# A change to a kernel

A Trainium2 kernel in raw Bass. Each change is traced through the code before it is run; then its result is given, and at the end why.

## The inputs

From the reference program:

~~~python
D_MODEL = 1024
BATCH = 1
SEQ = 256
DEPTH = 1
N_HEADS_ATTN = 8
HEAD_DIM = 64
ROPE_DIM = HEAD_DIM // 4
ROPE_THETA = 500000.0
N_HEADS_IDX = 8
IDX_DIM = 64
TOPK_MAX = 256
Q_BLOCK = 128
N_POOL_GROUPS = 4
POOL_GROUP_DIM = 64
POOL_WINDOWS = (2, 4, 8, 16)
N_MEM = 256
N_HEADS_MEM = 4
N_BRANCHES = 3
N_EXPERTS = 32
TOP_K = 4
D_EXPERT = D_MODEL
SWIGLU_ALPHA = 1.702
SWIGLU_LIMIT = 7.0
MOE_BLOCK = 128
EPS = 1e-6
ATTN_W = N_HEADS_ATTN * HEAD_DIM
POOL_W = N_POOL_GROUPS * POOL_GROUP_DIM
MEM_W = N_HEADS_MEM * HEAD_DIM
IDXQ_W = N_HEADS_IDX * IDX_DIM
IN_SPLITS = (ATTN_W, ATTN_W, ATTN_W, IDXQ_W, IDX_DIM, N_HEADS_IDX, POOL_W, MEM_W)
IN_W = sum(IN_SPLITS)
kernel_name = "hybrid_dsa_pool_memory_moe_block"
_drawn_inputs = setup_inputs
def setup_inputs(seed: int = 0) -> dict:
    key = jax.random.key(seed)
    ks = jax.random.split(key, 24)
    f32 = jnp.float32
    L = DEPTH
    def nrm(k, shape, fan_in):
        return jax.random.normal(k, shape, f32) * (fan_in ** -0.5)
    def gain(k, shape):
        return 1.0 + 0.05 * jax.random.normal(k, shape, f32)
    def bias(k, shape, s=0.02):
        return s * jax.random.normal(k, shape, f32)
    return {
        "x": jax.random.normal(ks[0], (BATCH, SEQ, D_MODEL), f32),
        "mem": jax.random.normal(ks[1], (BATCH, N_MEM, D_MODEL), f32),
        "norm_mix_g": gain(ks[2], (L, D_MODEL)),
        "w_in": nrm(ks[3], (L, D_MODEL, IN_W), D_MODEL),
        "w_gate": nrm(ks[4], (L, D_MODEL, N_BRANCHES * D_MODEL), D_MODEL),
        "b_gate": bias(ks[5], (L, N_BRANCHES * D_MODEL)),
        "w_proj_attn": nrm(ks[6], (L, ATTN_W, D_MODEL), ATTN_W),
        "w_proj_pool": nrm(ks[7], (L, POOL_W, D_MODEL), POOL_W),
        "w_proj_mem": nrm(ks[8], (L, MEM_W, D_MODEL), MEM_W),
        "pool_w_group": nrm(ks[9], (L, N_POOL_GROUPS, POOL_GROUP_DIM, POOL_GROUP_DIM), POOL_GROUP_DIM),
        "pool_scale": gain(ks[10], (L, POOL_W)),
        "mem_norm_g": gain(ks[11], (L, D_MODEL)),
        "w_mem_kv": nrm(ks[12], (L, D_MODEL, 2 * MEM_W), D_MODEL),
        "w_out": nrm(ks[13], (L, D_MODEL, D_MODEL), D_MODEL),
        "norm_ffn_g": gain(ks[14], (L, D_MODEL)),
        "w_router": nrm(ks[15], (L, D_MODEL, N_EXPERTS), D_MODEL),
        "b_router": bias(ks[16], (L, N_EXPERTS), 0.01),
        "w_up": nrm(ks[17], (L, N_EXPERTS, D_MODEL, 2 * D_EXPERT), D_MODEL),
        "b_up": bias(ks[18], (L, N_EXPERTS, 2 * D_EXPERT)),
        "w_down": nrm(ks[19], (L, N_EXPERTS, D_EXPERT, D_MODEL), D_EXPERT),
        "b_down": bias(ks[20], (L, N_EXPERTS, D_MODEL)),
        "norm_final_g": gain(ks[21], (D_MODEL,)),
    }
def setup_inputs(seed=0):
    import zlib
    import numpy as np
    out = dict(_drawn_inputs(seed))
    spreads = {}
    factors = {'b_gate': 3.714, 'mem_norm_g': 3.436, 'b_up': 5.587, 'b_down': 6.378}
    for name, (base, spread) in spreads.items():
        noise = np.random.default_rng([zlib.crc32(name.encode()), seed]).standard_normal(out[name].shape)
        drawn = base * np.exp(spread * noise) if base else spread * noise
        out[name] = __import__('jax').numpy.asarray(drawn.astype(out[name].dtype))
    for name, factor in factors.items():
        out[name] = (out[name] * factor).astype(out[name].dtype)
    return out
~~~

## The kernel

This version passes the check below. Parts that the changes do not touch are left out, as marked.

~~~python
from contextlib import ExitStack
import concourse.bass as bass
from concourse import mybir
F32 = mybir.dt.float32
BF16 = mybir.dt.bfloat16
F32R = mybir.dt.float32r
I32 = mybir.dt.int32
ALU = mybir.AluOpType
ACT = mybir.ActivationFunctionType
AX = mybir.AxisListType
P = 128
S = 256
B = S // P
D = 1024
KC = D // P
M = 256
HEADS = 8
IHEADS = 8
MHEADS = 4
MPAIRS = MHEADS // 2
PAIRS = (MHEADS + HEADS) // 2
HD = 64
ROPE = 16
HALF = ROPE // 2
TOPK = S // 4
G = 4
NE = 32
TOP = 4
FE = 1024
EPS = 1e-6
ALPHA = 1.702
LIMIT = 7.0
SLOTS = 64
MAX_ROUNDS = S // SLOTS
BIG = 3.0e38
TAKEN = -3.4e38
UNSEL = -1.0e30
C_Q, C_K, C_V, C_IQ, C_IK, C_IW, C_U, C_QM = 0, 512, 1024, 1536, 2048, 2112, 2120, 2376
IN_W = 2632
A_W = C_QM - C_IK
GB = 2 * KC + 2
N_CONST = 9
RING_SLOTS = 4
RS = 4096
FRONT = ["A", "IQ", "Q", "K", "V", "QM", "KV", "G0", "G1", "G2", "G3", "G4", "G5", "PA", "PPM", "O0", "O1"]
UP_W = 2 * FE
UP_CHUNKS = D // P
DOWN_W = 2 * D
DOWN_SLOTS = FE // P // 2
DOWN0 = UP_CHUNKS * UP_W
RING_W = DOWN0 + DOWN_SLOTS * DOWN_W
PIECE_W = 2 * UP_W
UP_PIECES = UP_CHUNKS // 2
DOWN_PIECES = DOWN_SLOTS // 2
PIECES = UP_PIECES + DOWN_PIECES
WSLOTS = 10
GROUP = 8
ROUND_SKIPS = ((), (5,), (), (8,), ())
SLOT_OF = [s for skips in ROUND_SKIPS for s in range(WSLOTS) if s not in skips]
USES = [SLOT_OF.count(s) for s in range(WSLOTS)]
USE_OF = [SLOT_OF[:m].count(s) for m, s in enumerate(SLOT_OF)]
PIECE_BEFORE = [max(n for n in range(-GROUP * PIECES, m) if SLOT_OF[n] == s) for m, s in enumerate(SLOT_OF)]
assert UP_W == DOWN_W and len(SLOT_OF) == GROUP * PIECES and NE % GROUP == 0 and SLOT_OF[:WSLOTS] == list(range(WSLOTS))
UNITS = [(name, "rows", j) for name in ("A", "IQ", "Q", "K", "V") for j in range(KC // 2)]
# ... lines 65 to 68 left out
XE_BANK, PUT_BANK, ACT_BANK, DOWN_BANK, XET_BANK = 2, 3, 4, 5, 6
BACK_BANKS = (4, 7, 3, 6)
UNIT_SLOTS = 3
UNIT_W = 1024
def psum_jobs():
    jobs = [("gains", "dve")]
    jobs += [(("xT", j), "dve") for j in range(4)]
    jobs += [(("A", b), "dve") for b in range(B)]
    jobs += [(("IQ", b), "act") for b in range(B)]
    jobs += [(("memT", j), "dve") for j in range(4)]
    jobs += [(("iqT", j), "act") for j in range(2)] + [("ikT", "act")]
    jobs += [(("Q", b), "act") for b in range(B)]
    jobs += [(("idx", h), "act") for h in range(IHEADS)]
    jobs += [("pool", "dve")]
    jobs += [(("K", b), "act") for b in range(B)] + [("mix", "dve")]
    jobs += [(("V", b), "act") for b in range(B)]
    jobs += [("qmT", "act"), ("kmT", "act"), ("vm", "act")]
    jobs += [(("qT", j), "act") for j in range(2)] + [(("kT", j), "act") for j in range(2)]
    jobs += [(("sc", n), "act") for n in range(2)]
    for m in range(PAIRS):
        jobs += [(("gate", 4 * m + i), "act") for i in range(2)]
        jobs += [(("pT", 2 * m + i), "act") for i in range(2)]
        if m + 1 < PAIRS:
            jobs += [(("sc", 2 * m + 2 + i), "act" if m + 1 < MPAIRS else "dve") for i in range(2)]
            jobs += [(("gate", 4 * m + 2 + i), "act") for i in range(2)] + [(("o", m), "dve")]
        else:
            jobs += [(("gate", 4 * m + 2), "act"), (("o", m), "dve"), (("gate", 4 * m + 3), "act")]
    for f in range(KC):
        jobs += [(("br", f, i), "dve") for i in range(3)]
    jobs += [(("out", 0, 0), "dve"), (("out", 0, 1), "dve"), (("out", 1, 0), "dve")]
    jobs += [(("x2T", 0, 0), "act"), (("x2T", 0, 1), "act"), (("out", 1, 1), "dve")]
    jobs += [(("x2T", 1, 0), "act"), (("x2T", 1, 1), "act"), ("logits", "dve")]
    jobs += [("pos", "dve"), ("total", "dve")]
    return jobs
JOBS = psum_jobs()
FILLED = {name: n + 1 for n, (name, _) in enumerate(JOBS)}
BANK = {name: n % 8 for n, (name, _) in enumerate(JOBS)}
OWNER = dict(JOBS)
EMPTIED = {}
for _o in ("act", "dve"):
    for _n, _name in enumerate([j for j, o in JOBS if o == _o]):
        EMPTIED[_name] = _n + 1
LAST_USE = {"KV": FILLED["vm"]}
LAST_USE |= {b: FILLED["out", B - 1, 1] for b in ("O0", "O1")}
LAST_SPLIT = {name: n + 1 for n, (name, _, _) in enumerate(UNITS)}
def unit_read(u):
    name, kind, j = UNITS[u]
    if kind == "rows":
        if j < KC // 2 - 1:
            return "unit_used", sum(1 for _, k, i in UNITS[:u + 1] if k == "rows" and i < KC // 2 - 1)
        return "bank_filled", FILLED[name, 1]
    if name == "QM":
        return ("bank_filled", FILLED["qmT"]) if j == 1 else ("unit_used", 5 * (KC // 2 - 1) + 1)
    return "bank_filled", FILLED["br", j, 2] if name == "P" else FILLED["gate", 4 * int(name[1]) + j]
def hybrid_layer_kernel(nc, x, mem, w_in, w_gate, w_proj_attn, w_proj_pool, w_proj_mem, gains, pool_w_group,
                        w_mem_kv, w_out, norm_ffn_g, w_router, b_router, w_up, b_up, w_down, b_down,
                        norm_final_g, ident_c, iota_c, before_c, causal_c, rope_c, pool_c, expert_c, out):
    ctx = ExitStack()
    with ctx:
        def sb(name, shape, dt=F32):
            return ctx.enter_context(nc.sbuf_tensor(name, shape, dt))
        def sem(name):
            return ctx.enter_context(nc.semaphore(name))
        ring_at = nc.sbuf_base + (-nc.sbuf_base) % 32
        ring = sb("ring", [P, RING_W])
        unit_hi = nc.alloc_sbuf_tensor_at("unit_hi", [P, UNIT_SLOTS, UNIT_W], F32R, offset=ring_at + 4 * DOWN0)
        unit_lo = nc.alloc_sbuf_tensor_at("unit_lo", [P, UNIT_SLOTS, UNIT_W], F32R,
                                          offset=ring_at + 4 * (DOWN0 + UNIT_SLOTS * UNIT_W))
        xT_lo = nc.alloc_sbuf_tensor_at("xT_lo", [P, KC, S], F32R, offset=ring_at + 4 * (DOWN0 + 2 * UNIT_SLOTS * UNIT_W))
        h_s = sb("h_s", [P, B, D])
        xn_at = nc.sbuf_base + (-nc.sbuf_base) % 32
        xn_area = sb("xn_area", [P, B, D])
        xn_parts = nc.alloc_sbuf_tensor_at("xn_parts", [P, 8, S], F32R, offset=xn_at)
        def at(name, shape, offset, dt=F32):
            return nc.alloc_sbuf_tensor_at(name, shape, dt, offset=offset)
        gm_at = nc.sbuf_base + (-nc.sbuf_base) % 32
        gm_area = sb("gm_area", [P, 3 * KC * S + B * D])
        gate_area = at("gate_area", [P, 3 * KC, S], gm_at)
        mem_at = gm_at + 4 * 3 * KC * S
        mem_s = at("mem_s", [P, B, D], mem_at)
        mem_parts = at("mem_parts", [P, 2, S], mem_at, F32R)
        qe_at = nc.sbuf_base + (-nc.sbuf_base) % 32
        qe_area = sb("qe_area", [P, PIECE_W])
        qk_area = at("qk_area", [P, 2 * HEADS // 2 * S], qe_at)
        xT_at = nc.sbuf_base + (-nc.sbuf_base) % 32
        xv_area = sb("xv_area", [P, PIECE_W])
        xT_area = at("xT_area", [P, KC * S], xT_at)
        xT_hi = at("xT_hi", [P, KC, S], xT_at, F32R)
        vp_area = at("vp_area", [P, 2 * HEADS * HD + 2 * B * S], xT_at + 4 * KC * S)
        memT_at = nc.sbuf_base + (-nc.sbuf_base) % 32
        my_area = sb("my_area", [P, KC * M + 6 * S + 2 * (P + S)])
        memT = at("memT", [P, KC, M], memT_at)
        memT_parts = at("memT_parts", [P, 8, S], memT_at, F32R)
        yT_at = memT_at + 4 * KC * M
        yl_area = at("yl_area", [P, 6 * S + 2 * (P + S)], yT_at)
        yT_parts = at("yT_parts", [P, 4, S], yT_at, F32R)
        ib_area = sb("ib_area", [P, S + 2 * (P + S)])
        misc = sb("misc", [P, 1536])
        pT_s = sb("pT_s", [P, 2, 2 * S])
        wg_s = sb("wg_s", [P, G // 2, HD])
        br_s = sb("br_s", [P, B, NE])
        ident = sb("ident", [P, P])
        iota = sb("iota", [P, P])
        before = sb("before", [P, P])
# ... lines 173 to 177 left out
        gate_b = sb("gate_b", [P, 3 * KC])
# ... lines 179 to 194 left out
        def view(area, start, *dims):
            n = 1
            for d in dims:
                n *= d
            flat = area[:].rearrange("p a b -> p (a b)") if len(area.shape) == 3 else area[:]
            flat = flat[:, start:start + n]
            if len(dims) == 2:
                return flat.rearrange("p (a b) -> p a b", a=dims[0])
            if len(dims) == 3:
                return flat.rearrange("p (a b c) -> p a b c", a=dims[0], b=dims[1])
            return flat
# ... lines 206 to 210 left out
        gates = gate_area
# ... lines 212 to 223 left out
        bias = view(ib_area, P + 2 * S, P + S)
# ... lines 225 to 227 left out
        merged = view(xT_area, 0, KC, S)
        u_s = view(misc, 0, B, G * HD)
        ik_s = view(misc, 512, B, 2 * HD)
        iw_s = view(misc, 768, B, IHEADS)
        graw = view(misc, 1024, P)[0:64]
        pooledT = view(pT_s, 0, G // 2, S)
        relu_s = lg_s
        mix_t = view(yl_area, 6 * S, 3, S)
        x2T = memT
        b_rows = view(mem_s, 0, 512 + 256)
        b_split = [view(mem_s, 768 + 384 * i, 384).bitcast(BF16) for i in range(3)]
        b_part = misc[:, :].bitcast(BF16)
        wr_s = view(yl_area, UP_W, KC, NE)
        gf_bc = view(ib_area, 0, D)
        g2_bc = view(vp_area, 0, D)
        glu = view(gate_area, 0, FE // 2)
        lin = view(gate_area, 512, FE // 2)
        sig = view(gate_area, 1024, FE // 2)
        act_s = view(gate_area, 1536, FE // 2)
        xeT = view(gate_area, 2048, KC // 2, P)
        actT = view(gate_area, 2560, KC // 2, P)
        sel_slot = view(gate_area, 3072, B, SLOTS)
        put = view(gate_area, 3200, B, P)
        putT = view(gate_area, 3456, B, P)
        hot = view(gate_area, 3712, SLOTS // 2).bitcast(BF16)
        wslot = [ring[:, n * PIECE_W:(n + 1) * PIECE_W] for n in range(PIECES)]
        wslot += [view(qe_area, 0, PIECE_W), view(gm_area, 4096, PIECE_W), view(xv_area, 0, PIECE_W),
                  view(my_area, 0, PIECE_W)]
        y_s = view(pT_s, 0, D // 2)
        xe_s = view(pT_s, D // 2, D // 2)
        fin = mem_s
        psum = ctx.enter_context(nc.psum_tensor("psum", [P, 8, 512], F32))
# ... lines 260 to 264 left out
        got_const = sem("got_const")
        got_late = sem("got_late")
        got_router = sem("got_router")
        got_bias = sem("got_bias")
        bias_split = sem("bias_split")
        got_block = [sem(f"got_block{i}") for i in range(RING_SLOTS)]
        got_piece = [sem(f"got_piece{i}") for i in range(WSLOTS)]
        bank_filled = sem("bank_filled")
        act_emptied = sem("act_emptied")
        dve_emptied = sem("dve_emptied")
        emptied = {"act": act_emptied, "dve": dve_emptied}
        ones_set = sem("ones_set")
        hi_ready = sem("hi_ready")
        lo_ready = sem("lo_ready")
        unit_used = sem("unit_used")
        xT_hi_ready = sem("xT_hi_ready")
        got_eps = sem("got_eps")
        inverse = sem("inverse")
        lin_ready = sem("lin_ready")
        squares = sem("squares")
        scaled = sem("scaled")
        roped = sem("roped")
        relu_used = sem("relu_used")
        max_ready = sem("max_ready")
        exp_ready = sem("exp_ready")
# ... lines 290 to 323 left out
        def ring_block(n, cols):
            s = (n % RING_SLOTS) * RS
            return ring[:, s:s + KC * cols].rearrange("p (k n) -> p k n", n=cols)
        def rows(w):
            return w.rearrange("(k p) n -> p k n", p=P)
        def unit_views(u):
            name, kind, j = UNITS[u]
            cols = {"A": A_W, "QM": 256, "P": D}.get(name, 512)
            w = ring_block(FRONT.index("PA" if name == "P" else name), cols)
            src = w[:, 2 * j:2 * j + 2, :] if kind == "rows" else w[:, :, j * P:(j + 1) * P]
            k, n = src.shape[1], src.shape[2]
            hi, lo = (t[:, u % UNIT_SLOTS, 0:k * n].rearrange("p (k n) -> p k n", n=n) for t in (unit_hi, unit_lo))
            return src, hi, lo
        def block_arrived(eng, name):
            n = FRONT.index(name)
            eng.wait_ge(got_block[n % RING_SLOTS], 16 * (n // RING_SLOTS + 1))
            return n
        def both_arrived(eng):
            block_arrived(eng, "PA")
            n = FRONT.index("PPM")
            eng.wait_ge(got_block[n % RING_SLOTS], 16 * (n // RING_SLOTS + 2))
        def bank(name):
            return psum[:, BANK[name], :]
        def rounds_of(eng):
            return nc.values_load(rounds_i[0:1, 0:1], engines=[eng.engine], min_val=1, max_val=MAX_ROUNDS)
# ... lines 349 to 384 left out
            def load(e, n, slot):
                if n < UP_PIECES:
                    src_w = w_up[bass.ds(e, 1), n, :, :].rearrange("a p n -> (a p) n")
                else:
                    src_w = w_down[bass.ds(e, 1), n - UP_PIECES, :, :].rearrange("a p n -> (a p) n")
                sp.dma_start(wslot[slot], src_w).then_inc(got_piece[slot], 16)
            last = {n % RING_SLOTS: name for n, name in enumerate(FRONT)}
            def load_over(name):
                for q in range(RING_SLOTS):
                    if last[q] == name:
                        load(0, q, q)
# ... lines 396 to 420 left out
            def load_group(g, first):
                e0, n_group = g
                for m in range(first, GROUP * PIECES):
                    sp.wait_ge(piece_used, n_group * (GROUP * PIECES) + PIECE_BEFORE[m] + 1)
                    load(e0 + m // PIECES, m % PIECES, SLOT_OF[m])
# ... lines 426 to 440 left out
        def _(pool):
            nc.gpsimd.memset(ones[:], 1.0).then_inc(ones_set, 1)
            for u in range(len(UNITS)):
                src, hi, lo = unit_views(u)
                pool.wait_ge(hi_ready, u + 1)
                nc.gpsimd.tensor_tensor(lo, src, hi.bitcast(F32), ALU.subtract).then_inc(lo_ready, 1)
        @block.scalar
        def _(act):
            own = [0]
            def link(ins):
                own[0] += 1
                ins.then_inc(act_own, 1)
                act.wait_ge(act_own, own[0])
            act.dma_start(ident[:], ident_c).then_inc(got_ident, 16)
            act.dma_start(graw[0:gains.shape[0], :], gains).then_inc(got_gains, 16)
            def squares_of(src, at, b):
                return nc.scalar.activation(view(gate_area, 2048 + 1024 * b, D), src[:, b, :], ACT.Square,
                                            accum_out=st[:, at + b:at + b + 1])
            def root(at):
                nc.scalar.activation(st[:, at + 4:at + 6], st[:, at:at + 2], ACT.Sqrt, bias=eps_s[:, 0:1],
                                     scale=1.0 / D).then_inc(squares, 1)
            def split(u):
                if u >= UNIT_SLOTS:
                    which, value = unit_read(u - UNIT_SLOTS)
                    act.wait_ge({"unit_used": unit_used, "bank_filled": bank_filled}[which], value)
                if u == 0 or UNITS[u][0] != UNITS[u - 1][0]:
                    if UNITS[u][0] == "P":
                        both_arrived(act)
                    else:
                        block_arrived(act, UNITS[u][0])
                src, hi, _ = unit_views(u)
                nc.scalar.activation(hi, src, ACT.Copy).then_inc(hi_ready, 1)
            act.wait_ge(got_eps, 1)
            nc.scalar.activation(warm[:], eps_s[:], ACT.Sqrt)
# ... lines 475 to 478 left out
            root(0)
            def empty(name):
                act.wait_ge(bank_filled, FILLED[name])
                return bank(name)
# ... lines 483 to 500 left out
            def copy(name, dst, part=None):
                t = empty(name)
                src_ap = t if part is None else part(t)
                nc.scalar.activation(dst, src_ap, ACT.Copy).then_inc(act_emptied, 1)
            def pair(t):
                return t.rearrange("p (c s) -> p c s", c=2)
# ... lines 507 to 516 left out
            for h in range(IHEADS):
# ... lines 518 to 520 left out
                nc.scalar.activation(relu_s[:, h % 2, :], t[:, 0:P + S], ACT.Relu, scale=HD ** -0.5)\
                  .then_inc(act_emptied, 1)
            nc.scalar.activation(warm[:], eps_s[:], ACT.Exp)
            for u in range(15, 19):
# ... lines 525 to 536 left out
            split(23)
            split(24)
            copy("qmT", qmT, pair)
            act.wait_ge(bank_filled, FILLED["vm"])
            copy("kmT", kmT, pair)
            copy("vm", vm_s, pair)
            for j in range(2):
                copy(("qT", j), qT[:, 2 * j:2 * j + 2, :], pair)
            for j in range(2):
                copy(("kT", j), kT[:, 2 * j:2 * j + 2, :], pair)
            link(nc.scalar.mul(gate_b[:], gT[:, GB:GB + 3 * KC], 0.5))
            def gate(m):
                t = empty(("gate", m))
                nc.scalar.activation(gates[:, m, :], t[:, 0:S], ACT.Tanh, bias=gate_b[:, m:m + 1], scale=0.5)\
                  .then_inc(act_emptied, 1)
                u = 22 + m + UNIT_SLOTS
                if u < len(UNITS):
                    split(u)
            def exps(n):
                act.wait_ge(max_ready, n + 1)
                if n >= 2:
                    act.wait_ge(bank_filled, FILLED["pT", n - 2])
                for b in range(B):
                    if n < MHEADS:
                        src_ap, w = bank(("sc", n))[:, b * M:(b + 1) * M], M
                    else:
                        src_ap, w = lg_s[:, n % 2, b * P:P + b * S], P * (b + 1)
                    ins = nc.scalar.activation(p_s[:, n % 2, b * S:b * S + w], src_ap, ACT.Exp,
                                               bias=sm[:, n % 2, b:b + 1], scale=HD ** -0.5,
                                               accum_out=sm[:, n % 2, 2 + b:3 + b])
                    if n < MHEADS and b == B - 1:
                        ins.then_inc(act_emptied, 1)
                        act.wait_ge(act_emptied, EMPTIED["sc", n])
                        nc.scalar.copy(sm[:, n % 2, 6:7], sm[:, n % 2, 2:3]).then_inc(exp_ready, 1)
                    elif b == B - 1:
                        ins.then_inc(exp_ready, 1)
            def copy_pT(n):
                t = empty(("pT", n))
                if n >= 2:
                    act.wait_ge(bank_filled, FILLED["o", n // 2 - 1])
                if n < MHEADS:
                    nc.scalar.activation(pT_s[:, n % 2, :], t, ACT.Copy).then_inc(act_emptied, 1)
                else:
                    nc.scalar.activation(pT_s[:, n % 2, 0:S + P], t[:, 0:S + P], ACT.Copy).then_inc(act_emptied, 1)
            act.wait_ge(dve_emptied, EMPTIED["mix"])
            exps(0)
# ... lines 583 to 597 left out
            act.dma_start(gf_bc, norm_final_g.to_broadcast([P, D])).then_inc(got_late, 16)
            act.dma_start(g2_bc, norm_ffn_g.to_broadcast([P, D])).then_inc(got_late, 16)
            for u in range(22 + 3 * KC + UNIT_SLOTS, len(UNITS)):
                split(u)
# ... lines 602 to 606 left out
            def copy_x2T(b, hf):
                t = empty(("x2T", b, hf))
                nc.scalar.activation(x2T[:, 4 * hf:4 * hf + 4, b * P:(b + 1) * P],
                                     t.rearrange("p (k s) -> p k s", k=4), ACT.Copy).then_inc(act_emptied, 1)
            copy_x2T(0, 0)
            copy_x2T(0, 1)
# ... lines 613 to 621 left out
            def copy_gathered(i):
                act.wait_ge(gathered, i + 1)
                nc.scalar.activation(xe_s, psum[:, XE_BANK, :], ACT.Copy).then_inc(xe_copied, 1)
            def copy_xeT(i):
                act.wait_ge(xe_turned, i + 1)
                nc.scalar.activation(xeT, psum[:, XET_BANK, :].rearrange("p (q c) -> p q c", c=P), ACT.Copy)\
                  .then_inc(xe_ready, 1)
# ... lines 629 to 632 left out
            with act.Fori(0, rounds) as r:
                with act.Fori(0, NE // GROUP) as g:
                    for u in range(GROUP):
                        e = g * GROUP + u
                        i = r * NE + e
                        act.wait_ge(glu_ready, i + 1)
                        nc.scalar.activation(sig, glu, ACT.Sigmoid, scale=ALPHA).then_inc(sig_ready, 1)
                        copy_gathered(i + 1)
                        act.wait_ge(put_turned, i + 1)
# ... lines 642 to 650 left out
            for b in range(B):
# ... lines 652 to 654 left out
                nc.scalar.activation(st[:, 28 + b:29 + b], st[:, 24 + b:25 + b], ACT.Sqrt, bias=eps_s[:, 0:1],
                                     scale=1.0 / D).then_inc(squares, 1)
        @block.vector
        def _(dve):
            own = [0]
            def link(ins):
                own[0] += 1
                ins.then_inc(dve_own, 1)
                dve.wait_ge(dve_own, own[0])
            nc.vector.memset(eps_s[:], EPS).then_inc(got_eps, 1)
            def inverse_rms(at, count):
                dve.wait_ge(squares, count)
                nc.vector.reciprocal(st[:, at + 6:at + 8], st[:, at + 4:at + 6]).then_inc(inverse, 1)
                dve.wait_ge(inverse, count)
            def scale_rows(dst, src, at, count):
                inverse_rms(at, count)
                for b in range(B):
                    nc.vector.tensor_scalar(dst[:, b, :], src[:, b, :], st[:, at + 6 + b:at + 7 + b], None, ALU.mult)\
                      .then_inc(scaled, 1)
            def empty(name):
                dve.wait_ge(bank_filled, FILLED[name])
                return bank(name)
# ... lines 677 to 700 left out
            def rotate(t, b, heads):
                v = t[:, b, :].rearrange("p (h d) -> p h d", h=heads)
                cc = rope[:, b:b + 1, 0:ROPE].to_broadcast([P, heads, ROPE])
                s1 = rope[:, b:b + 1, ROPE:ROPE + HALF].to_broadcast([P, heads, HALF])
                s2 = rope[:, b:b + 1, ROPE + HALF:2 * ROPE].to_broadcast([P, heads, HALF])
                c, s = rope_t[:, 0, 0:heads, :], rope_t[:, 1, 0:heads, :]
                nc.vector.tensor_tensor(c, v[:, :, 0:ROPE], cc, ALU.mult)
                nc.vector.tensor_tensor(s[:, :, 0:HALF], v[:, :, HALF:ROPE], s1, ALU.mult)
                link(nc.vector.tensor_tensor(s[:, :, HALF:ROPE], v[:, :, 0:HALF], s2, ALU.mult))
                nc.vector.tensor_tensor(v[:, :, 0:ROPE], c, s, ALU.add).then_inc(roped, 1)
                rotated[0] += 1
                dve.wait_ge(roped, rotated[0])
# ... lines 713 to 715 left out
            for b in range(B):
                dve.wait_ge(act_emptied, EMPTIED["IQ", b])
                rotate(iq_s, b, HEADS)
            for j in range(4):
# ... lines 720 to 725 left out
            for b in range(B):
                dve.wait_ge(act_emptied, EMPTIED["Q", b])
                rotate(q_s, b, HEADS)
            for h in range(IHEADS):
                dve.wait_ge(act_emptied, EMPTIED["idx", h])
                for b in range(B):
                    cols = slice(b * P, P + b * S)
# ... lines 733 to 744 left out
            def take_top(b, first, n):
                cols = slice(b * P, P + b * S)
                for _ in range(first, first + n):
                    link(nc.vector.max(out=top8[:, b, :], in_=idx[:, cols]))
                    link(nc.vector.match_replace(out=idx[:, cols], in_to_replace=top8[:, b, :], in_values=idx[:, cols],
                                                 imm_value=TAKEN))
                if first + n == TOPK // 8:
                    link(nc.vector.tensor_scalar(bias[:, cols], idx[:, cols], (TAKEN - BIG) / 2, UNSEL, ALU.is_gt,
                                                 ALU.mult))
                    d = slice(2 * b * P, (2 * b + 1) * P)
                    link(nc.vector.tensor_tensor(bias[:, d], bias[:, d], causal[:], ALU.add))
# ... lines 756 to 764 left out
            for b in range(B):
                dve.wait_ge(act_emptied, EMPTIED["K", b])
                rotate(k_s, b, HEADS)
            def bias_parts():
                dve.wait_ge(got_bias, 8 * 16)
                link(nc.vector.tensor_copy(b_split[0], b_rows))
                link(nc.vector.tensor_tensor(b_rows, b_rows, b_split[0], ALU.subtract))
                link(nc.vector.tensor_copy(b_split[1], b_rows))
                link(nc.vector.tensor_tensor(b_rows, b_rows, b_split[1], ALU.subtract))
                nc.vector.tensor_copy(b_split[2], b_rows).then_inc(bias_split, 1)
                nc.vector.tensor_copy(expert_b[:], expert_f[:]).then_inc(parts_ready, 1)
            def maxima(n):
                if n < MHEADS:
                    t = empty(("sc", n))
                    if n >= 2:
                        dve.wait_ge(p_ready, n - 1)
                    link(nc.vector.reduce_max(sm[:, n % 2, 4:6], t.rearrange("p (b s) -> p b s", b=B), AX.X))
                else:
                    t = empty(("sc", n))
                    dve.wait_ge(exp_ready, n - 1)
                    for b in range(B):
                        cols = slice(b * P, P + b * S)
                        ins = nc.vector.tensor_tensor(lg_s[:, n % 2, cols], t[:, cols], bias[:, cols], ALU.add)
                    ins.then_inc(dve_emptied, 1)
                    dve.wait_ge(dve_emptied, EMPTIED["sc", n])
                    for b in range(B):
                        cols = slice(b * P, P + b * S)
                        ins = nc.vector.reduce_max(sm[:, n % 2, 4 + b:5 + b], lg_s[:, n % 2, cols], AX.X)
                    link(ins)
                nc.vector.tensor_scalar(sm[:, n % 2, 0:2], sm[:, n % 2, 4:6], -HD ** -0.5, None, ALU.mult)\
                  .then_inc(max_ready, 1)
            def normalise(n):
                dve.wait_ge(exp_ready, n + 1)
                link(nc.vector.reciprocal(sm[:, n % 2, 4:6], sm[:, n % 2, 2:4]))
                for b in range(B):
                    w = M if n < MHEADS else P * (b + 1)
                    ins = nc.vector.tensor_scalar(p_s[:, n % 2, b * S:b * S + w], p_s[:, n % 2, b * S:b * S + w],
                                                  sm[:, n % 2, 4 + b:5 + b], None, ALU.mult)
                ins.then_inc(p_ready, 1)
            def take_o(m):
                t = empty(("o", m))
                name, c = ("mem", m) if m < MPAIRS else ("attn", m - MPAIRS)
                hi, lo = (y[:, c, :] for y in y_parts[name])
                link(nc.vector.tensor_copy(hi, t[:, 0:S]))
                nc.vector.tensor_tensor(lo, t[:, 0:S], hi.bitcast(F32), ALU.subtract).then_inc(dve_emptied, 1)
            bias_parts()
            for n in range(2):
                maxima(n)
            for n in range(2):
                normalise(n)
            for m in range(PAIRS):
                if m + 1 < PAIRS:
                    for n in (2 * m + 2, 2 * m + 3):
                        maxima(n)
                    for n in (2 * m + 2, 2 * m + 3):
                        normalise(n)
                take_o(m)
                if m == 3:
                    hi, lo = y_parts["pool"]
                    link(nc.vector.tensor_copy(hi, y_pool))
                    link(nc.vector.tensor_tensor(lo, y_pool, hi.bitcast(F32), ALU.subtract))
            dve.wait_ge(act_emptied, EMPTIED["gate", 3 * KC - 1])
            for f in range(KC):
                for i in range(3):
                    t = empty(("br", f, i))
                    ins = nc.vector.scalar_tensor_tensor(out=mix_t[:, i, :], in0=gates[:, KC * i + f, :], scalar=1.0,
                                                         in1=t[:, 0:S], op0=ALU.add, op1=ALU.mult)
                    ins.then_inc(dve_emptied, 1)
                dve.wait_ge(dve_emptied, EMPTIED["br", f, 2])
                link(nc.vector.tensor_tensor(mix_t[:, 0, :], mix_t[:, 0, :], mix_t[:, 1, :], ALU.add))
                nc.vector.tensor_tensor(merged[:, f, :], mix_t[:, 0, :], mix_t[:, 2, :], ALU.add)\
                  .then_inc(merged_ready, 1)
                dve.wait_ge(merged_ready, f + 1)
            dve.wait_ge(got_late, 32)
            for b in range(B):
                for hf in range(2):
                    t = empty(("out", b, hf))
                    cols = slice(hf * 512, hf * 512 + 512)
                    nc.vector.scalar_tensor_tensor(out=h_s[:, b, cols], in0=t, scalar=0.5, in1=h_s[:, b, cols],
                                                   op0=ALU.mult, op1=ALU.add).then_inc(dve_emptied, 1)
                    dve.wait_ge(dve_emptied, EMPTIED["out", b, hf])
                    nc.vector.tensor_tensor(xn2[:, b, cols], h_s[:, b, cols], g2_bc[:, cols], ALU.mult)\
# ... lines 847 to 876 left out
            def gather_columns(e, n):
                if n is not None:
                    dve.wait_ge(gathered, n)
                for b in range(B):
                    ins = nc.vector.tensor_scalar(sel_slot[:, b, :], iota[:, 0:SLOTS], posm[:, b, bass.ds(e, 1)],
                                                  st[:, 22 + b:23 + b], ALU.is_equal, ALU.mult)
                ins.then_inc(slots_ready, 1)
# ... lines 884 to 899 left out
            def take_back(n):
                for j in range(4):
                    b, hf = j // 2, j % 2
                    cols = slice(hf * 512, hf * 512 + 512)
                    dve.wait_ge(put_done, 4 * n + j + 1)
                    nc.vector.tensor_tensor(h_s[:, b, cols], psum[:, BACK_BANKS[j], :], h_s[:, b, cols],
                                            ALU.add).then_inc(added, 1)
            nc.vector.memset(putT, 0.0).then_inc(putT_ready, 1)
            nc.vector.memset(y_s, 0.0).then_inc(y_ready, 1)
# ... lines 909 to 911 left out
            with dve.Fori(0, rounds) as r:
                with dve.Fori(0, NE // GROUP) as g:
                    for u in range(GROUP):
# ... lines 915 to 932 left out
                        nc.vector.tensor_tensor(act_s, lin, sig, ALU.mult).then_inc(act_ready, 1)
                nc.vector.tensor_scalar(posm[:], posm[:], -float(SLOTS), None, ALU.add).then_inc(dve_own, 1)
                dve.wait_ge(dve_own, link_base + r + 1)
            take_back(NE * rounds)
# ... lines 937 to 947 left out
        def _(pe):
            def fill(name):
                n = FILLED[name] - 1
                if n >= 8:
                    prev, who = JOBS[n - 8]
                    pe.wait_ge(emptied[who], EMPTIED[prev])
                return bank(name)
            def done(ins):
                ins.then_inc(bank_filled, 1)
            pe.wait_ge(got_ident, 16)
# ... lines 958 to 961 left out
            def transposes(kind, src, count_sem, count):
                for j in range(4):
                    t = fill((kind, j))
                    for c in range(2):
                        k = 2 * j + c
                        for b in range(B):
                            if j == 0 and c == 0 and count_sem is not None:
                                pe.wait_ge(count_sem, count + b)
                            ins = nc.tensor.transpose(t[:, c * S + b * P:c * S + (b + 1) * P],
                                                      src[:, b, k * P:(k + 1) * P], ident[:])
                    done(ins)
            transposes("xT", xn_area, scaled, 1)
            n_unit = [0]
            def next_unit():
                u = n_unit[0]
                n_unit[0] += 1
                pe.wait_ge(lo_ready, u + 1)
                return unit_views(u)[1:]
            def three_passes(t, lhs, rhs, first, last):
                for n, (a, b) in enumerate(((0, 0), (0, 1), (1, 0))):
                    ins = nc.tensor.matmul(t, lhs[a], rhs[b], start=(first and n == 0), stop=(last and n == 2))
                return ins
# ... lines 984 to 1014 left out
            project("Q", 512)
            pe.wait_ge(act_emptied, EMPTIED["ikT"])
            def causal_scores(t, qt, kt):
                parts = (slice(0, HD), slice(HD, P))
                for i, part in enumerate(parts):
                    nc.tensor.matmul(t[i][:, 0:P], qt[part, 0:P], kt[part, 0:P], start=True, stop=True)
                for i, part in enumerate(parts):
                    done(nc.tensor.matmul(t[i][:, P:P + S], qt[part, P:S], kt[part, 0:S], start=True, stop=True))
# ... lines 1023 to 1043 left out
            def project_T(t, w, col0, rhs, chunks):
                for c in range(chunks):
                    for k in range(KC):
                        ins = nc.tensor.matmul(t[:, c * S:(c + 1) * S], w[:, k, col0 + c * P:col0 + (c + 1) * P],
                                               rhs[:, k, :], start=(k == 0), stop=(k == KC - 1))
                return ins
            def chunk_T(t, last_of_job):
                hi, lo = next_unit()
                for k in range(KC):
                    ins = three_passes(t, (hi[:, k, :], lo[:, k, :]), (xT_hi[:, k, :], xT_lo[:, k, :]), k == 0,
                                       k == KC - 1)
                ins.then_inc(bank_filled if last_of_job else unit_used, 1)
            t = fill("qmT")
            for c in range(2):
# ... lines 1058 to 1077 left out
            def scores(m):
                t = [fill(("sc", 2 * m + i)) for i in range(2)]
                if m < MPAIRS:
                    for b in range(B):
                        for i, part in enumerate((slice(0, HD), slice(HD, P))):
                            ins = nc.tensor.matmul(t[i][:, b * M:(b + 1) * M], qmT[part, m, b * P:(b + 1) * P],
                                                   kmT[part, m, :], start=True, stop=True)
                            if b == B - 1:
                                done(ins)
                else:
                    causal_scores(t, qT[:, m - MPAIRS, :], kT[:, m - MPAIRS, :])
            def turn_p(n):
                t = fill(("pT", n))
                pe.wait_ge(p_ready, n + 1)
                for s in range(2):
                    for b in range(B):
                        if n >= MHEADS and s > b:
                            continue
                        at = s * S + b * P if n < MHEADS or s == 0 else S
                        ins = nc.tensor.transpose(t[:, at:at + P], p_s[:, n % 2, b * S + s * P:b * S + (s + 1) * P],
                                                  ident[:])
                done(ins)
            def attend(m):
                t = fill(("o", m))
                pe.wait_ge(act_emptied, EMPTIED["pT", 2 * m + 1])
                for s in range(2):
                    for i in range(2):
                        part = slice(HD * i, HD * (i + 1))
                        n = 2 * m + i
                        if m < MPAIRS:
                            v, cols = vm_s[:, s, n * HD:(n + 1) * HD], slice(0, S)
                        else:
                            v, cols = v_s[:, s, (n - MHEADS) * HD:(n - MHEADS + 1) * HD], slice(s * P, S)
                        ins = nc.tensor.matmul(t[part, cols], v, pT_s[:, i, s * S:s * S + cols.stop - cols.start],
                                               start=(s == 0), stop=(s == 1))
                done(ins)
            def gate(m):
                chunk_T(fill(("gate", m))[:, 0:S], True)
            pe.wait_ge(act_emptied, EMPTIED["vm"])
            scores(0)
            for m in range(PAIRS):
                gate(4 * m)
                gate(4 * m + 1)
                turn_p(2 * m)
                turn_p(2 * m + 1)
                if m + 1 == MPAIRS:
                    pe.wait_ge(act_emptied, EMPTIED["kT", 1])
                if m + 1 < PAIRS:
                    scores(m + 1)
                gate(4 * m + 2)
                if m + 1 == PAIRS:
                    attend(m)
# ... lines 1130 to 1147 left out
            def project_out(b, hf):
                t = fill(("out", b, hf))
                w = ring_block(n1 if hf else n0, 512)
                for k in range(KC):
                    if b == 0 and hf == 0:
                        pe.wait_ge(merged_ready, k + 1)
                    ins = nc.tensor.matmul(t, merged[:, k, b * P:(b + 1) * P], w[:, k, :], start=(k == 0),
                                           stop=(k == KC - 1))
                done(ins)
            def turn_h(b, hf):
                t = fill(("x2T", b, hf))
                pe.wait_ge(scaled, 2 * B + 2 * b + hf + 1)
                for c in range(4):
                    k = 4 * hf + c
                    ins = nc.tensor.transpose(t[:, c * P:(c + 1) * P], xn2[:, b, k * P:(k + 1) * P], ident[:])
                done(ins)
# ... lines 1164 to 1171 left out
            def logits(b):
                pe.wait_ge(act_emptied, EMPTIED["x2T", b, 1])
                for k in range(KC):
                    ins = nc.tensor.matmul(t_logits[:, b * NE:(b + 1) * NE], x2T[:, k, b * P:(b + 1) * P], wr_s[:, k, :],
                                           start=(k == 0), stop=(k == KC - 1))
                return ins
# ... lines 1178 to 1190 left out
            def gather(n):
                pe.wait_ge(slots_ready, n + 1)
                for b in range(B):
                    for hf in range(2):
                        ins = nc.tensor.matmul(psum[hf * SLOTS:(hf + 1) * SLOTS, XE_BANK, :], sel_slot[:, b, :],
                                               xn2[:, b, hf * 512:hf * 512 + 512], start=(b == 0), stop=(b == B - 1))
                ins.then_inc(gathered, 1)
            def turn_gathered(n):
                pe.wait_ge(xe_copied, n + 1)
                for q in range(KC // 2):
                    ins = nc.tensor.transpose(psum[:, XET_BANK, q * P:(q + 1) * P], xe_s[:, q * P:(q + 1) * P], ident[:])
                ins.then_inc(xe_turned, 1)
            def put_back(n):
                pe.wait_ge(y_ready, n + 1)
                pe.wait_ge(putT_ready, n + 1)
                for j in range(4):
                    b, hf = j // 2, j % 2
                    part = slice(hf * SLOTS, (hf + 1) * SLOTS)
                    nc.tensor.matmul(psum[:, BACK_BANKS[j], :], putT[part, b, :], y_s[part, :],
                                     start=True, stop=True).then_inc(put_done, 1)
            def bank_free(n):
                last = [name for name, _ in JOBS if BANK[name] == n][-1]
                pe.wait_ge(emptied[OWNER[last]], EMPTIED[last])
# ... lines 1214 to 1217 left out
            pe.wait_ge(dve_emptied, EMPTIED["total"])
            pe.wait_ge(act_emptied, EMPTIED["x2T", 1, 1])
            pe.wait_ge(parts_ready, 1)
            pe.wait_ge(got_parts, 24 * 16)
            pe.wait_ge(route_done, 1)
            rounds = rounds_of(pe)
            def piece(u, n, n_group):
                m = u * PIECES + n
                s = SLOT_OF[m]
                pe.wait_ge(got_piece[s], 16 * (n_group * USES[s] + USE_OF[m] + 1))
                return wslot[s]
            with pe.Fori(0, rounds) as r:
                with pe.Fori(0, NE // GROUP) as g:
                    n_group = r * (NE // GROUP) + g
                    for u in range(GROUP):
# ... lines 1233 to 1236 left out
                        for k in range(UP_CHUNKS):
# ... lines 1238 to 1240 left out
                            for c in range(2):
# ... lines 1242 to 1246 left out
                                if k == UP_CHUNKS - 1:
# ... lines 1248 to 1251 left out
                                    for lo, col in tiles:
                                        at = col + FE * c
                                        bias_ins = nc.tensor.matmul(psum[lo:lo + SLOTS, c, :], hot[0:96, :],
                                                                    b_part[0:96, at:at + 512], start=False, stop=True)
                                    bias_ins.then_inc(up_done if c == 1 else glu_done, 1)
                            if k % 2 == 1 and k < UP_CHUNKS - 1:
                                ins.then_inc(piece_used, 1)
# ... lines 1259 to 1287 left out
def shape_constants():
    import numpy as np
    f = np.float32
    iota = np.tile(np.arange(SLOTS, dtype=f), (P, P // SLOTS))
    before = np.triu(np.ones((P, P), f), 1)
# ... lines 1293 to 1300 left out
        lo = np.maximum(t + 1 - w, 0)
        inside = (t[:, None] >= lo[None, :]) & (t[:, None] <= t[None, :])
        pool[:, g, :] = inside / (t + 1 - lo)[None, :] - (t[:, None] == t[None, :])
    expert = np.tile(np.eye(NE, dtype=f), (3, 1))
    return {"ident": np.eye(P, dtype=f), "iota": iota, "before": before, "causal": causal, "rope": rope,
            "pool": pool, "expert": expert}
_INS = ["x", "mem", "w_in", "w_gate", "w_proj_attn", "w_proj_pool", "w_proj_mem", "gains", "pool_w_group", "w_mem_kv",
        "w_out", "norm_ffn_g", "w_router", "b_router", "w_up", "b_up", "w_down", "b_down", "norm_final_g",
        "c_ident", "c_iota", "c_before", "c_causal", "c_rope", "c_pool", "c_expert"]
def kernel(**inputs):
# ... lines 1311 to 1314 left out
    data = {k: np.ascontiguousarray(v) for k, v in inputs.items()}
# ... lines 1316 to 1325 left out
    for name in _INS:
        a = data[name]
        arrays[f"in_{name}"] = a
        args.append(nc.dram_tensor(f"in_{name}", a.shape, mybir.dt.from_np(a.dtype), kind="ExternalInput").ap())
    args.append(nc.dram_tensor("out_0", (1, S, D), F32, kind="ExternalOutput").ap())
# ... lines 1331 to 1334 left out
~~~

## The check

Each version is built for the chip and then run in the instruction-level simulator with its race detector on. The run must end, and the outputs must be finite and agree with the reference within bounds. A version can fail by a data race, a semaphore race, a deadlock, NaN or inf, wrong values, a read of memory that it has not written, or a refusal by the build. The simulator fills memory that was never written with NaN and refuses most reads of bytes that still belong to an earlier tile.

## Change 1, to the kernel above

~~~diff
--- before.py
+++ after.py
@@ -86,13 +86,13 @@
     jobs += [(("qT", j), "act") for j in range(2)] + [(("kT", j), "act") for j in range(2)]
     jobs += [(("sc", n), "act") for n in range(2)]
     for m in range(PAIRS):
-        jobs += [(("gate", 4 * m + i), "act") for i in range(2)]
+        jobs += [(("gate", 4 * m + i), "dve") for i in range(2)]
         jobs += [(("pT", 2 * m + i), "act") for i in range(2)]
         if m + 1 < PAIRS:
             jobs += [(("sc", 2 * m + 2 + i), "act" if m + 1 < MPAIRS else "dve") for i in range(2)]
-            jobs += [(("gate", 4 * m + 2 + i), "act") for i in range(2)] + [(("o", m), "dve")]
+            jobs += [(("gate", 4 * m + 2 + i), "dve") for i in range(2)] + [(("o", m), "dve")]
         else:
-            jobs += [(("gate", 4 * m + 2), "act"), (("o", m), "dve"), (("gate", 4 * m + 3), "act")]
+            jobs += [(("gate", 4 * m + 2), "dve"), (("o", m), "dve"), (("gate", 4 * m + 3), "dve")]
     for f in range(KC):
         jobs += [(("br", f, i), "dve") for i in range(3)]
     jobs += [(("out", 0, 0), "dve"), (("out", 0, 1), "dve"), (("out", 1, 0), "dve")]
@@ -134,7 +134,8 @@
         unit_hi = nc.alloc_sbuf_tensor_at("unit_hi", [P, UNIT_SLOTS, UNIT_W], F32R, offset=ring_at + 4 * DOWN0)
         unit_lo = nc.alloc_sbuf_tensor_at("unit_lo", [P, UNIT_SLOTS, UNIT_W], F32R,
                                           offset=ring_at + 4 * (DOWN0 + UNIT_SLOTS * UNIT_W))
-        xT_lo = nc.alloc_sbuf_tensor_at("xT_lo", [P, KC, S], F32R, offset=ring_at + 4 * (DOWN0 + 2 * UNIT_SLOTS * UNIT_W))
+        vp_area = nc.alloc_sbuf_tensor_at("vp_area", [P, 2 * HEADS * HD + 2 * B * S], F32,
+                                          offset=ring_at + 4 * (DOWN0 + 2 * UNIT_SLOTS * UNIT_W))
         h_s = sb("h_s", [P, B, D])
         xn_at = nc.sbuf_base + (-nc.sbuf_base) % 32
         xn_area = sb("xn_area", [P, B, D])
@@ -153,8 +154,9 @@
         xT_at = nc.sbuf_base + (-nc.sbuf_base) % 32
         xv_area = sb("xv_area", [P, PIECE_W])
         xT_area = at("xT_area", [P, KC * S], xT_at)
+        xT_parts = at("xT_parts", [P, 2, KC, S], xT_at, F32R)
         xT_hi = at("xT_hi", [P, KC, S], xT_at, F32R)
-        vp_area = at("vp_area", [P, 2 * HEADS * HD + 2 * B * S], xT_at + 4 * KC * S)
+        xT_lo = at("xT_lo", [P, KC, S], xT_at + 4 * KC * S, F32R)
         memT_at = nc.sbuf_base + (-nc.sbuf_base) % 32
         my_area = sb("my_area", [P, KC * M + 6 * S + 2 * (P + S)])
         memT = at("memT", [P, KC, M], memT_at)
@@ -239,7 +241,7 @@
         b_part = misc[:, :].bitcast(BF16)
         wr_s = view(yl_area, UP_W, KC, NE)
         gf_bc = view(ib_area, 0, D)
-        g2_bc = view(vp_area, 0, D)
+        g2_bc = view(xv_area, KC * S, D)
         glu = view(gate_area, 0, FE // 2)
         lin = view(gate_area, 512, FE // 2)
         sig = view(gate_area, 1024, FE // 2)
@@ -274,6 +276,7 @@
         dve_emptied = sem("dve_emptied")
         emptied = {"act": act_emptied, "dve": dve_emptied}
         ones_set = sem("ones_set")
+        gates_ready = sem("gates_ready")
         hi_ready = sem("hi_ready")
         lo_ready = sem("lo_ready")
         unit_used = sem("unit_used")
@@ -546,12 +549,12 @@
                 copy(("kT", j), kT[:, 2 * j:2 * j + 2, :], pair)
             link(nc.scalar.mul(gate_b[:], gT[:, GB:GB + 3 * KC], 0.5))
             def gate(m):
-                t = empty(("gate", m))
-                nc.scalar.activation(gates[:, m, :], t[:, 0:S], ACT.Tanh, bias=gate_b[:, m:m + 1], scale=0.5)\
-                  .then_inc(act_emptied, 1)
                 u = 22 + m + UNIT_SLOTS
                 if u < len(UNITS):
                     split(u)
+                act.wait_ge(dve_emptied, EMPTIED["gate", m])
+                nc.scalar.activation(gates[:, m, :], gates[:, m, :], ACT.Tanh, bias=gate_b[:, m:m + 1], scale=0.5)\
+                  .then_inc(gates_ready, 1)
             def exps(n):
                 act.wait_ge(max_ready, n + 1)
                 if n >= 2:
@@ -812,18 +815,30 @@
                 maxima(n)
             for n in range(2):
                 normalise(n)
+            def gate_sum(m):
+                t = empty(("gate", m))
+                link(nc.vector.tensor_copy(gates[:, m, :], t[:, S:2 * S]))
+                nc.vector.tensor_tensor(gates[:, m, :], t[:, 0:S], gates[:, m, :], ALU.add).then_inc(dve_emptied, 1)
             for m in range(PAIRS):
+                gate_sum(4 * m)
+                gate_sum(4 * m + 1)
                 if m + 1 < PAIRS:
                     for n in (2 * m + 2, 2 * m + 3):
                         maxima(n)
+                    gate_sum(4 * m + 2)
                     for n in (2 * m + 2, 2 * m + 3):
                         normalise(n)
-                take_o(m)
+                    gate_sum(4 * m + 3)
+                    take_o(m)
+                else:
+                    gate_sum(4 * m + 2)
+                    take_o(m)
+                    gate_sum(4 * m + 3)
                 if m == 3:
                     hi, lo = y_parts["pool"]
                     link(nc.vector.tensor_copy(hi, y_pool))
                     link(nc.vector.tensor_tensor(lo, y_pool, hi.bitcast(F32), ALU.subtract))
-            dve.wait_ge(act_emptied, EMPTIED["gate", 3 * KC - 1])
+            dve.wait_ge(gates_ready, 3 * KC)
             for f in range(KC):
                 for i in range(3):
                     t = empty(("br", f, i))
@@ -1112,7 +1127,12 @@
                                                start=(s == 0), stop=(s == 1))
                 done(ins)
             def gate(m):
-                chunk_T(fill(("gate", m))[:, 0:S], True)
+                t = fill(("gate", m))
+                hi, lo = next_unit()
+                for k in range(KC):
+                    nc.tensor.matmul(t, hi[:, k, :], xT_parts[:, :, k, :], start=(k == 0), stop=(k == KC - 1))
+                    ins = nc.tensor.matmul(t[:, 0:S], lo[:, k, :], xT_hi[:, k, :], start=False, stop=(k == KC - 1))
+                done(ins)
             pe.wait_ge(act_emptied, EMPTIED["vm"])
             scores(0)
             for m in range(PAIRS):
~~~

### Trace

**Step 1, the hunks in order.**
- `psum_jobs`: all 24 `gate` jobs change owner from `act` to `dve`. The order is kept, so `FILLED` and `BANK` stay and `EMPTIED` is recomputed.
- Ring aliases: `vp_area` takes the ring place that `xT_lo` had.
- `xv_area` aliases: `xT_parts` [P,2,KC,S] is new at `xT_at`, and `xT_lo` goes to `xT_at + 4*KC*S`.
- `g2_bc` becomes `view(xv_area, KC * S, D)`.
- A semaphore `gates_ready` is added.
- ACT `gate(m)`: `split(u)` comes first, then a wait on `dve_emptied`, then Tanh in place on `gates[:, m, :]`.
- DVE: `gate_sum(m)` is added at four places per pair, and the wait before the branches becomes `gates_ready, 3 * KC`.
- PE `gate(m)`: one 512-column product and one 256-column product per k.

**Step 2, the job order against DVE's program.** Emptied counts only work if DVE empties in job order.
- For m=0 the DVE jobs are gate0, gate1, gate2, gate3, o0, because sc2 and sc3 belong to ACT. The code runs sums 0, 1, maxima 2 and 3 (no `dve_emptied`), sum 2, normalise, sum 3, `take_o(0)`. They match.
- For m=2 the jobs are gate8, gate9, sc6, sc7, gate10, gate11, o2. The code runs sums 8, 9, maxima 6 and 7 (each incrementing), sums 10, 11, then `take_o(2)`. They match.
- For m=5 the jobs are gate20, gate21, gate22, o5, gate23. The `else` arm gives exactly this.
- ACT's list only loses the gates, so the order of its remaining jobs is unchanged.

**Step 3, memory moves.**
- `DOWN0` = 8·2048 = 16384 and 2·3·1024 = 6144, so `vp_area` begins at float 22528. Its size is 2·8·64 + 2·2·256 = 2048, ending at 24576 = `RING_W`. The old `xT_lo` was 8·256 = 2048, so it fits exactly.
- The front blocks end at 4·4096 = 16384 and `unit_lo` at 22528, so neither reaches it.
- `wslot[5]` is 20480..24576. It also covers `unit_lo` slot 2, last used by unit 53 (the last P unit), read until `FILLED["br", 7, 2]`. The sp waits are left out. A load there already has to follow that use, and PE's last `turn_p` and `attend` precede it in PE order.
- `xv_area` has `PIECE_W` = 4096 floats. `xT_lo` fills 2048..4096 and `g2_bc` 2048..3072, the same bytes `g2_bc` held before, so the later overwrite by `wslot[8]` meets the same bytes.
- The V and P views of `vp_area` are left out. The views defined on that name move with it, away from the new `xT_lo`.

**Step 4, does the `g2_bc` DMA now overwrite live `xT_lo`?** The last reader is PE's gate 23. ACT starts the DMA after its gate code, whose last call waits `dve_emptied` at `EMPTIED["gate", 23]`. That increment follows DVE's wait for `FILLED["gate", 23]`, carried by PE's last matmul. The calls between are left out, but the following split loop starts at `22 + 3 * KC + UNIT_SLOTS`, which places all 24 gate calls earlier. P units use `y_parts` as the other operand by the printed branch structure, though those lines are left out.

**Step 5, PE arithmetic and written bits.**
- `xT_parts[:, :, k, :]` has steps 2048 and 1, counts 2 and 256. That is 512 moving columns, the Trainium skill's tensor-engine limit, and 512 fp32 outputs fill one bank.
- Part 0 is `xT_hi`'s bytes. Part 1 starts 2048 floats later, which is `xT_lo`. Both are written as F32R under those names before the earlier projections use them.
- At k=0 the wide matmul has `start=True`, setting bits on all 512 columns. The narrow one has `start=False` and adds to columns 0:256. At k=4 both add. At k=7 the wide one has `stop=True` and the narrow one follows with `start=False`. The PSUM page of the Trainium skill states that the last flag leaves the bits set, so it adds.
- The low half is hi·xhi + lo·xhi and the high half hi·xlo. Their sum has the same three products as `three_passes`.
- Is the [P,512] output accepted with [P,2,256] moving data? The counts are equal; the Trainium skill does not say more about the builder's form.

**Step 6, `gate_sum` operands.** The copy reads PSUM 256:512 and writes SBUF. `link` waits for its completion. The add has one PSUM and one SBUF tensor input, which is legal. Both bank reads finish before `dve_emptied` rises, and the next filler waits through `emptied[who]`. No two engines meet in a gate bank.

**Step 7, who orders `gates`?** DVE writes, ACT waits for that exact count, applies Tanh and increments `gates_ready`. DVE waits for 24 before the first branch reads. ACT's squares of x at 2048 in `gate_area` precede the first filled gate through the normalised x that PE had to transpose. The bias still enters in Tanh.

**Step 8, can the new waits close a cycle?**
- Start: gate0 and gate1 need `kmT` and `vm` emptied and units 22, 23. DVE reaches `gate_sum(0)` after `normalise(1)`, which needs exps 0 and 1. The old ACT-owned order sc0, sc1, gate0 puts these before ACT's gate 0.
- m=0: gate2 needs sc0 emptied, gate3 needs sc1, o0 needs gate0. gate3's unit 25 is split in ACT `gate(0)`, before its Tanh wait. DVE maxima 2 and 3 precede sum 2, so exps can run.
- Middle, m=1: gate4 needs gate1, sc5 needs gate2, gate6 needs gate3, gate7 needs o0. All were emptied in DVE's previous trip.
- Suspicion: sum 4m+3 comes after `normalise(2m+3)`, so ACT must run exps 2m+3 before gate 4m+3. For m=0 the old count order sc2, sc3, gate2, gate3 shows that. For m≥1 the ACT calls are left out and no printed line contradicts it.
- Last: gate23 needs unit 45, split in ACT `gate(20)`. Units from 49 are split later, after branch reads. DVE's wait for 24 tanh results needs only sum 23, already issued.

**Step 9, moved `split`.** Unit 25+m waits for unit 22+m, whose read is `FILLED["gate", m]`, the same condition as before. Its block arrival does not visibly depend on Tanh m. Moving it ahead of the new wait therefore overwrites nothing live.

**Step 10, forecast.** No fault follows from the printed lines. The riskiest new access is PE's wide read of `xT_parts` beside the reused `xT_lo` bytes; the DMA over them is held by `act.wait_ge(dve_emptied, EMPTIED["gate", m])`. The remaining doubts are the builder's view of the three-dimensional moving operand and the unprinted ACT call order. The version is expected to pass.

Verdict before the run: it passes the check (chance of passing: 80 in 100).

### Result

The version read memory that it had not written, or went out of bounds.

~~~text
RuntimeError: Attempt to read data for sbuf tensor xT_parts_58 (id: 21) accessed memory that's potentially conflicting with
  - xT_hi_59 (line 144, 
~~~

## Trying a fix

The message, cut after "line 144,", says that a read through `xT_parts` meets bytes that conflict with `xT_hi`. `xT_parts`, `xT_hi` and `xT_lo` are three separate allocations over one 4096-float range. The hi and lo values are likely written, in left-out lines, through the two narrow names; PE's gate then reads both halves as `xT_parts[:, :, k, :]`, so the bytes still belong to `xT_hi`, and the second half to `xT_lo`. The change set this off with its new `xT_parts` allocation and wide read. A wait cannot cure it: writer and reader must use one tensor. Making both names slices of `xT_parts` moves every left-out writer and reader at once and keeps the 512-column product. `g2_bc` and `merged` are each written and read through one tensor, so they need no such repair.

~~~diff
--- before.py
+++ after.py
@@ -156,6 +156,6 @@
         xT_area = at("xT_area", [P, KC * S], xT_at)
         xT_parts = at("xT_parts", [P, 2, KC, S], xT_at, F32R)
-        xT_hi = at("xT_hi", [P, KC, S], xT_at, F32R)
-        xT_lo = at("xT_lo", [P, KC, S], xT_at + 4 * KC * S, F32R)
+        xT_hi = xT_parts[:, 0, :, :]
+        xT_lo = xT_parts[:, 1, :, :]
         memT_at = nc.sbuf_base + (-nc.sbuf_base) % 32
         my_area = sb("my_area", [P, KC * M + 6 * S + 2 * (P + S)])
~~~

Writes and reads of the two halves now name `xT_parts`, at the same addresses: slice 0 starts at float 0 and slice 1 at float 2048. No count or space total changes. The build had already accepted the wide operand before the run refused its read. The new risk is a left-out use that needs a tensor where a slice now stands; a later ordering fault at the moved `vp_area` or in the left-out ACT calls could also have been hidden. Passing is likely. Chance of passing: 85 in 100.

The patched version stopped with an error in the simulator.

~~~text
RuntimeError: I-3543: start=False matmul into psum outside an open accumulation group in that PSUM bank (none started, already stopped, or the data belongs to another group): missing start=True?
~~~

### A second try, on top of the first

The first fault no longer shows; the run now stops on one likely hidden behind it, at `I-3543`. The message names no line, but says that a `start=False` matmul met no open group. In PE's new gate, k=0 opens the group with the wide product. At k=7 that product carries `stop=(k == KC - 1)`, which closes it, and the narrow `start=False` product into `t[:, 0:S]` comes after. The skill's PSUM page lets the chip add there, but the check wants an open group. The change set this off by marking two stops where the second product is last. The stop has to stay on the narrow product alone, which also carries `done`. In `attend`, for `m >= MPAIRS`, a `start=False` product over columns P:S likewise closes what 0:S opened.

~~~diff
--- before.py
+++ after.py
@@ -1131,5 +1131,5 @@
                 hi, lo = next_unit()
                 for k in range(KC):
-                    nc.tensor.matmul(t, hi[:, k, :], xT_parts[:, :, k, :], start=(k == 0), stop=(k == KC - 1))
+                    nc.tensor.matmul(t, hi[:, k, :], xT_parts[:, :, k, :], start=(k == 0), stop=False)
                     ins = nc.tensor.matmul(t[:, 0:S], lo[:, k, :], xT_hi[:, k, :], start=False, stop=(k == KC - 1))
                 done(ins)
~~~

The group now stays open from the wide product at k=0 to the narrow one at k=7, so every `start=False` product finds it open. The sums and the semaphore counts do not change. The risk is that the narrow stop covers only columns 0:256 while `gate_sum` also reads 256:512; `attend` closes with a narrower product and passes, which weighs against it. Later faults in left-out ordering remain possible. Chance of passing: 77 in 100.

The patched version passed the check.

The passing run confirms both repairs together: slices of `xT_parts` end the refused read, and `stop=False` on the wide product keeps the group open. The addresses and sums stay the same, so the patch satisfies the check's bookkeeping rather than changing what the program computes; the patched version was not run on a chip. It gives up no overlap or product. That `xT_lo` was written under its own name was a guess at left-out lines.

## Why change 1 failed

The deciding rules are the check's. Most reads, the wide matmul's here among them, have to go through the tensor whose bytes were written; equal addresses do not satisfy the check. In this kernel a `start=False` product needs a group that no earlier `stop=True` has closed.

Before the change, `xT_hi` and `xT_lo` were read under their own names, and `three_passes` set its stop on the last product alone (`n == 2`).

By the code's addresses, and with the waits that both patches left as they were, a chip would likely read the intended values, and its last flag closes nothing.

The trace in hindsight. Step 5 went wrong twice. It says "Both are written as F32R under those names before the earlier projections use them" and takes that as covering the wide read. Those names are `xT_hi` and `xT_lo`, while the read uses `xT_parts`. The three `at(...)` lines, the absence of any write to `xT_parts` in the diff that introduces it, and the check's refusal of bytes belonging to another tile pointed to the fault beforehand.

The same step saw at k=7 that "the wide one has `stop=True` and the narrow one follows with `start=False`". It judged this by what a chip does with the last flag, where the check asks for an open group.

Step 10 named the `xT_parts` access as the riskiest, but closed it with `act.wait_ge(dve_emptied, EMPTIED["gate", m])`. That wait orders the later DMA and says nothing about who wrote the bytes. Its "No fault follows from the printed lines" was false as well: the diff prints the stop at k=7 ahead of the `start=False` product that follows it.

Step 3 is incomplete: `wslot[5]` at 20480..24576 covers slot 1 of `unit_lo` (20480..21504) as well as slot 2 (21504..22528). The verdict does not turn on it. The bank and unit counts of step 8 recount correctly.

To carry over. When a change adds an alias tensor spanning existing ones so that one instruction can read both, check that the bytes are written through that same tensor or slices of it. Matching offsets and dtypes do not satisfy this simulator. When it also regroups products into one bank, check that within each accumulation group no `start=False` product follows one that carries the stop flag, even where a chip ignores that flag; a stop before a new `start=True` in the same bank, as in `project_T`, is fine.
